# A change to a kernel

A Trainium2 kernel in raw Bass. Each change is traced through the code before it is run; then its result is given, and at the end why.

## The inputs

From the reference program:

~~~python
D_MODEL = 1024
BATCH = 1
SEQ = 512
DEPTH = 2
HEAD_DIM = 64
A_HEADS = 8
A_KV_HEADS = 2
B_HEADS = 8
B_KV_HEADS = 2
IDX_HEADS = 8
IDX_DIM = 64
WINDOW = 128
BLOCK = 128
TOPK_MAX = 256
ROPE_THETA = 10000.0
D_FF = ((-(-8 * D_MODEL // 3)) + 255) // 256 * 256
ALPHA = (2.0 * DEPTH) ** 0.25
BETA = (8.0 * DEPTH) ** -0.25
A_Q = A_HEADS * HEAD_DIM
A_KV = A_KV_HEADS * HEAD_DIM
B_Q = B_HEADS * HEAD_DIM
B_KV = B_KV_HEADS * HEAD_DIM
I_Q = IDX_HEADS * IDX_DIM
I_K = IDX_DIM
I_W = IDX_HEADS
_PIECES = [A_Q, A_KV, A_KV, B_Q, B_KV, B_KV, I_Q, I_K]
SPLITS = [int(v) for v in np.cumsum(_PIECES)]
D_IN = SPLITS[-1] + I_W
kernel_name = "hybrid_swa_sink_dsa_deepnorm_adaln"
_drawn_inputs = setup_inputs
def setup_inputs(seed: int = 0) -> dict:
    key = jax.random.key(seed)
    ks = jax.random.split(key, 20)
    f32 = jnp.float32
    nrm = lambda k, shape, s: jax.random.normal(k, shape, f32) * s
    x = nrm(ks[0], (BATCH, SEQ, D_MODEL), 1.0)
    c = nrm(ks[1], (BATCH, D_MODEL), 1.0)
    offset = jax.random.randint(ks[2], (BATCH, 1), 0, 1024, dtype=jnp.int32)
    positions = offset + jnp.arange(SEQ, dtype=jnp.int32)[None, :]
    w_ada = nrm(ks[3], (DEPTH, D_MODEL, 6 * D_MODEL), 0.5 * D_MODEL ** -0.5)
    b_ada = nrm(ks[4], (DEPTH, 6 * D_MODEL), 0.01)
    col_scale = np.ones((D_IN,), np.float32)
    col_scale[SPLITS[1]:SPLITS[2]] = BETA
    col_scale[SPLITS[4]:SPLITS[5]] = BETA
    w_in = nrm(ks[5], (DEPTH, D_MODEL, D_IN), D_MODEL ** -0.5) * jnp.asarray(col_scale)
    attn_sinks = nrm(ks[6], (DEPTH, A_HEADS), 1.0)
    g_a = 1.0 + nrm(ks[7], (DEPTH, A_Q), 0.02)
    g_b = 1.0 + nrm(ks[8], (DEPTH, B_Q), 0.02)
    w_o = nrm(ks[9], (DEPTH, A_Q + B_Q, D_MODEL), BETA * (A_Q + B_Q) ** -0.5)
    ln1_g = 1.0 + nrm(ks[10], (DEPTH, D_MODEL), 0.02)
    ln1_b = nrm(ks[11], (DEPTH, D_MODEL), 0.02)
    w_gate = nrm(ks[12], (DEPTH, D_MODEL, D_FF), D_MODEL ** -0.5)
    w_up = nrm(ks[13], (DEPTH, D_MODEL, D_FF), D_MODEL ** -0.5)
    w_down = nrm(ks[14], (DEPTH, D_FF, D_MODEL), BETA * D_FF ** -0.5)
    ln2_g = 1.0 + nrm(ks[15], (DEPTH, D_MODEL), 0.02)
    ln2_b = nrm(ks[16], (DEPTH, D_MODEL), 0.02)
    return {"x": x, "c": c, "positions": positions, "w_ada": w_ada, "b_ada": b_ada,
            "w_in": w_in, "attn_sinks": attn_sinks, "g_a": g_a, "g_b": g_b, "w_o": w_o,
            "ln1_g": ln1_g, "ln1_b": ln1_b, "w_gate": w_gate, "w_up": w_up, "w_down": w_down,
            "ln2_g": ln2_g, "ln2_b": ln2_b}
def setup_inputs(seed=0):
    import zlib
    import numpy as np
    out = dict(_drawn_inputs(seed))
    spreads = {}
    factors = {'attn_sinks': 4.013, 'g_a': 6.032, 'g_b': 5.72}
    for name, (base, spread) in spreads.items():
        noise = np.random.default_rng([zlib.crc32(name.encode()), seed]).standard_normal(out[name].shape)
        drawn = base * np.exp(spread * noise) if base else spread * noise
        out[name] = __import__('jax').numpy.asarray(drawn.astype(out[name].dtype))
    for name, factor in factors.items():
        out[name] = (out[name] * factor).astype(out[name].dtype)
    return out
~~~

## The kernel

This version passes the check below. Parts that the changes do not touch are left out, as marked.

~~~python
from contextlib import ExitStack
import numpy as np
import concourse.bass as bass
from concourse import mybir
F32 = mybir.dt.float32
F32R = mybir.dt.float32r
I32 = mybir.dt.int32
ALU = mybir.AluOpType
ACT = mybir.ActivationFunctionType
P = 128
D_MODEL, SEQ, DEPTH = 1024, 512, 2
HD = 64
HEADS = 8
# ... lines 14 to 20 left out
T = SEQ // P
KD = D_MODEL // P
# ... lines 23 to 28 left out
CP = tuple(KD // k for k in CK)
C0P = tuple(sum(CP[:c]) for c in range(5))
# ... lines 31 to 34 left out
RING = 4
# ... lines 36 to 40 left out
BANKS = {0: 0, 1: 4, 2: 0, 3: 0, WO0: 0, WO1: 4, DN00: 0, DN01: 4, DN10: 4, DN11: 0}
# ... lines 42 to 48 left out
QB_BANK = 5
# ... lines 50 to 59 left out
ASIDE_FROM = 3 * KD + 4
# ... lines 61 to 82 left out
def build_trunk(nc, x, c_col, positions, inv_freq, weights, w_ada, b_ada, b_gate, ln_col, ln_row, sinks, g_col, out):
    with ExitStack() as ctx:
        def sb(name, shape, dt=F32, on=ctx):
            return on.enter_context(nc.sbuf_tensor(name, shape, dt))
        def sem(name):
            return ctx.enter_context(nc.semaphore(name))
        bank = [ctx.enter_context(nc.psum_tensor(f"bank{i}", [P, 512], F32)) for i in range(8)]
# ... lines 90 to 96 left out
        ada_w = sb("ada_w", [P, RING, PW])
# ... lines 98 to 104 left out
        cos_t = sb("cos_t", [P, T, HD])
        sin_t = sb("sin_t", [P, T, HD])
# ... lines 107 to 112 left out
        nsink = sb("nsink", [P, DEPTH, HEADS])
# ... lines 114 to 126 left out
        with ExitStack() as att:
            pq = sb("pq", [P, 2, T, 512], on=att)
            pk = sb("pk", [P, T, 256], on=att)
            v_b = sb("v_b", [P, T, P + HD], on=att)
            v_a = sb("v_a", [P, T, P + HD], on=att)
# ... lines 132 to 139 left out
        angles = pq[:, 1, 0:2]
# ... lines 141 to 154 left out
        raw_in = [sem(f"raw_in{i}") for i in range(RING)]
        ada_first_in = [sem(f"ada_first_in{i}") for i in range(2 * KD)]
# ... lines 157 to 162 stand in the diff
        out_done = sem("out_done")
        consts = sem("consts")
# ... lines 165 to 173 left out
        h_hi = sem("h_hi")
        h_lo = sem("h_lo")
        proj_evac = sem("proj_evac")
# ... lines 177 to 179 left out
        roped = sem("roped")
# ... lines 181 to 183 left out
        rotated = sem("rotated")
# ... lines 185 to 212 left out
        ada_used = sem("ada_used")
# ... lines 214 to 217 left out
        mod_reduced = sem("mod_reduced")
# ... lines 219 to 238 left out
        def wait_phase(eng, l, q, t):
            if place(q, t) < T - 1:
                eng.wait_ge(tile_done, l * 33 + 3 * q + place(q, t) + 1)
            else:
                eng.wait_ge(piece_used, used(l, PHASES[q][0] + PHASES[q][1] - 1))
# ... lines 244 to 249 left out
        def parts_free(eng, stage, t):
            back = 2 if stage == 0 else 1
            if stage > 0 or t >= back:
                eng.wait_ge(h_hi, at_tile(stage, t) - back)
                eng.wait_ge(h_lo, at_tile(stage, t) - back)
        def at_tile(stage, t):
# ... lines 256 to 261 stand in the diff
            return 64 * l + 8 * u + h + 1
        def at_unit(l, u):
# ... lines 264 to 289 left out
        def rope_views(c, t):
            heads = (8, 4, 8, 2, 8)[c]
            v = pk[:, t, 0:heads * HD] if c in (1, 3) else pq[:, (c // 2) % 2, t, :]
# ... lines 293 to 306 stand in the diff
        block = ctx.enter_context(nc.Block())
        @block.sync
# ... lines 309 to 334 left out
        def _(pool):
            fetched = [2 * KD]
            def ada_fetch(upto):
                while fetched[0] < upto:
                    n = fetched[0]
                    pool.wait_ge(ada_used, n - RING + 1)
                    if n < 2 * KD + RING:
                        pool.wait_ge(mod_reduced, 2)
                    pool.dma_start(ada_w[:, n % RING, :], w_ada[n // KD, n % KD]).then_inc(ada_in[n % RING], 16)
                    fetched[0] += 1
            def rsqrt(l, r):
                n = rs_index(l, r)
                pool.wait_ge(rs_asked, n + 1)
# ... lines 348 to 356 stand in the diff
                pool.wait_ge(rotated, at_roped(l, c, t))
                rotate_sum(nc.gpsimd, c, t).then_inc(roped, 1)
            def gain(l, j):
                p = l * NP + WO_P + j
                pool.wait_ge(raw_in[p % RING], 16 * (p // RING + 1))
                for cols, g in gained(p):
                    m = nc.gpsimd.tensor_scalar(w_raw[:, p % RING, cols], w_raw[:, p % RING, cols], g, None, ALU.mult)
# ... lines 364 to 370 left out
            def affine(stage, t):
                pool.wait_ge(row_in, 32 * stage)
                pool.wait_ge(x_transposed, at_tile(stage, t))
                for half in range(2):
                    cols = slice(half * HALF, (half + 1) * HALF)
                    m = nc.gpsimd.tensor_tensor(xs[:, t, cols], xs[:, t, cols], g_row[:, cols], ALU.mult)
# ... lines 377 to 382 left out
            def ln_rows(stage):
                if stage > 1:
                    pool.wait_ge(affine_done, at_tile(stage - 2, T - 1))
                pool.dma_start(g_row[:], ln_row[stage - 1, 0:1, :].to_broadcast([P, D_MODEL])).then_inc(row_in, 16)
                pool.dma_start(b_row[:], ln_row[stage - 1, 1:2, :].to_broadcast([P, D_MODEL])).then_inc(row_in, 16)
# ... lines 388 to 407 left out
                    summed += 1
            for l in range(DEPTH):
# ... lines 410 to 429 stand in the diff
                    if i in ROPE_AT:
                        rope(l, 4, ROPE_AT.index(i))
                    if i == ROPE_AT[-1]:
                        pool.wait_ge(roped, at_roped(l, 4, T - 1))
                        pool.dma_start(scratch[:], b_gate[2 * l].to_broadcast([P, D_MODEL])).then_inc(gate_in[0], 16)
# ... lines 435 to 445 left out
                if l == 0:
# ... lines 447 to 453 left out
                    ada_fetch(6 * DEPTH * KD)
# ... lines 455 to 458 left out
        def _(pe):
# ... lines 460 to 467 left out
            def transpose_x(stage, t, b0):
# ... lines 469 to 471 left out
                else:
                    pe.wait_ge(xhat_ready, at_tile(stage - 1, t))
                if t >= 2:
                    pe.wait_ge(h_scaled_dve, scaled_dve(stage, t - 2))
                    pe.wait_ge(h_scaled_act, at_tile(stage, t - 2))
# ... lines 477 to 510 left out
            def accumulate(l, q, j0, j1, a_hi, a_lo, nk, width, wait_tile, wait_rows=None):
                p0, n = PHASES[q]
                for j in range(j0, j1):
# ... lines 514 to 517 left out
                    for t in range(T):
# ... lines 519 to 521 left out
                        for kk in range(nk):
                            k = j * nk + kk
                            cols = slice(kk * width, (kk + 1) * width)
                            m = split_product(bank[BANKS[q] + t][:, 0:width], a_hi[:, k, rows], a_lo[:, k, rows],
# ... lines 526 to 529 left out
                        elif j == n - 1:
                            m.then_inc(tile_done, 1)
            def finish_tile(l, q, t, a_hi, a_lo, wait_tile):
# ... lines 533 to 536 left out
                for j in range(n - 4, n):
# ... lines 538 to 540 left out
                    for kk in range(2):
                        k = 2 * j + kk
                        cols = slice(kk * 512, (kk + 1) * 512)
                        m = split_product(bank[BANKS[q] + t][:], a_hi[:, k, rows], a_lo[:, k, rows],
# ... lines 545 to 549 left out
            def project_first(l):
                p0, n = PHASES[0]
                def block(t, j):
# ... lines 553 to 555 left out
                    if j == 0:
                        pe.wait_ge(h_lo, at_tile(2 * l, t))
# ... lines 558 to 560 left out
                    for kk in range(CK[0]):
                        k = j * CK[0] + kk
                        cols = slice(kk * CW[0], (kk + 1) * CW[0])
                        m = split_product(bank[BANKS[0] + t][:], hT_hi[:, k, rows], hT_lo[:, k, rows],
# ... lines 565 to 567 left out
                    elif j == n - 1:
# ... lines 569 to 583 left out
            def project(l, c, j0, j1):
                def wait_tile(t):
                    if c == 1:
# ... lines 587 to 593 stand in the diff
                rows = slice(t * P, (t + 1) * P)
                for j in range(2, n):
# ... lines 596 to 598 left out
                    for kk in range(CK[2]):
                        k = j * CK[2] + kk
                        cols = slice(kk * CW[2], (kk + 1) * CW[2])
                        m = split_product(bank[BANKS[2] + t][:], hT_hi[:, k, rows], hT_lo[:, k, rows],
# ... lines 603 to 607 left out
            def project_keys(l, j, tiles):
                p = PHASES[3][0] + j
                s = slot(l, p)
                for t in tiles:
# ... lines 612 to 618 stand in the diff
                        cols = slice(kk * CW[3], (kk + 1) * CW[3])
                        m = split_product(bank[BANKS[3] + t][:, 0:CW[3]], hT_hi[:, k, rows], hT_lo[:, k, rows],
# ... lines 621 to 623 left out
                    elif j == CP[3] - 1:
                        m.then_inc(tile_done, 1)
            def wait_bank2(l, before):
                kind, n = before
                if kind == "y":
                    pe.wait_ge(yT_hi, at_unit(l, n))
                    pe.wait_ge(yT_lo, at_unit(l, n))
# ... lines 631 to 643 stand in the diff
                        pe.wait_ge(qk_ready, at_chunk(l, 2, 0))
                else:
# ... lines 646 to 650 left out
            def transpose_keys(l, c, t):
                pe.wait_ge(roped_dve, at_roped(l, c, t))
                if t == 0:
# ... lines 654 to 660 stand in the diff
            def index_scores(l, i, h0, h1):
                t = IDX_TILES[i]
                for h in range(h0, h1):
                    n = 24 * l + 8 * i + h
                    if i == 0 and h < 3:
                        pe.wait_ge(qk_ready, at_chunk(l, 1, 0))
                    elif i == 0 and h == 3:
                        pe.wait_ge(qk_ready, at_chunk(l, 1, T - 1))
# ... lines 669 to 671 left out
                    pe.matmul(index_bank(h)[:, 0:(t + 1) * P], qT[g:g + HD, 0, h // 2, t * P:(t + 1) * P],
                              kiT[g:g + HD, 0:(t + 1) * P], start=True, stop=True).then_inc(idx_scored, 1)
            def head_scores(l, u, h):
                kind, t = UNITS[u]
                lo, hi = keys_of(UNITS[u])
# ... lines 677 to 687 stand in the diff
                    pe.wait_ge(keys_zeroed, 2 * (l + 1))
                a = int(kind == "A")
# ... lines 690 to 701 left out
            def head_values(l, u, h):
                kind, t = UNITS[u]
                lo, hi = keys_of(UNITS[u])
                wait_pT(pe, l, u, h)
                if h == 0:
# ... lines 707 to 713 stand in the diff
                w = P if h < HEADS - 1 else HD
                for b in range(nb):
                    m = pe.matmul(bank[u % 2][:, h * HD:h * HD + w], pT[:, h % PT_RING, b * P:(b + 1) * P],
# ... lines 717 to 724 left out
            def project_qb(l, t, j):
                p = PHASES[4][0] + j
# ... lines 727 to 733 stand in the diff
                    k = j * CK[4] + kk
                    cols = slice(kk * CW[4], (kk + 1) * CW[4])
# ... lines 736 to 739 left out
                elif j == CP[4] - 1:
                    m.then_inc(tile_done, 1)
            def out_first(l, t):
# ... lines 743 to 746 left out
                elif t == 3:
# ... lines 748 to 784 left out
            def gate_up(l, g):
# ... lines 786 to 804 left out
                if g == 0:
                    for half in range(2):
                        pe.wait_ge(h_lo, at_tile(2 * l + 1, 2 * half + 1))
# ... lines 808 to 826 left out
            def down(l, g, half):
# ... lines 828 to 832 left out
                def wait_tile(t):
                    if q == DN00 and t == 0:
                        pe.wait_ge(h_scaled_dve, scaled_dve(2 * l + 1, T - 1))
                        pe.wait_ge(h_scaled_act, at_tile(2 * l + 1, T - 1))
                        pe.wait_ge(z_done, at_z(l, WO0, T - 1))
                    elif q == DN00 and t == T - 1:
                        pe.wait_ge(mod_taken, ADA_COLUMNS)
                    elif q in (DN01, DN11) and t == 0:
# ... lines 841 to 843 left out
                    elif q == DN10:
# ... lines 845 to 864 left out
            for l in range(DEPTH):
# ... lines 866 to 881 left out
                for t in range(T):
                    transpose_q(l, 2, t)
# ... lines 884 to 890 stand in the diff
                project_qb(l, 0, 2)
                attention(l)
# ... lines 893 to 918 left out
        def _(act):
            conv = [0]
            def convert(l, upto):
                while conv[0] < min(l * NP + upto, DEPTH * NP):
                    p = conv[0]
                    if WO_P <= p % NP < WO_P + 8:
                        act.wait_ge(weight_gained, 8 * l + p % NP - WO_P + 1)
                    else:
                        act.wait_ge(raw_in[p % RING], 16 * (p // RING + 1))
                    act.wait_ge(piece_used, p + 1)
                    nc.scalar.activation(w_hi[:, p % RING, :], w_raw[:, p % RING, :], ACT.Copy).then_inc(hi_ready, 1)
                    conv[0] += 1
            def build_h(stage, t, b0, upto):
                act.wait_ge(coef_ready, stage + 1)
                act.wait_ge(x_transposed, at_tile(stage, t))
# ... lines 934 to 937 left out
                elif t == 0 and stage > 0:
# ... lines 939 to 945 left out
                convert(stage // 2, upto)
                act.wait_ge(h_scaled_act, at_tile(stage, t))
                act.wait_ge(h_scaled_dve, scaled_dve(stage, t))
                nc.scalar.activation(hT_hi[:, :, t * P:(t + 1) * P],
                                     h_part(stage, t)[:].rearrange("p (k s) -> p k s", k=KD), ACT.Copy)\
                    .then_inc(h_hi, 1)
            def evacuate(l, c, t):
                wait_phase(act, l, c, t)
                src = bank[QB_BANK if c == 4 else BANKS[c] + t]
                if c in (0, 2, 4):
                    if l > 0 and c == 0:
                        act.wait_ge(qk_transposed, at_chunk(l - 1, 4, t))
                    elif l > 0 and c == 2:
                        act.wait_ge(p_transposed, 64 * l)
                    nc.scalar.activation(pq[:, (c // 2) % 2, t, :], src[:], ACT.Copy).then_inc(proj_evac, 1)
                elif c == 1:
                    if l > 0:
                        act.wait_ge(qk_transposed, at_chunk(l - 1, 3, t))
                    for d in range(2):
                        nc.scalar.activation(pk[:, t, d * HD:(d + 1) * HD], src[:, 0:HD], ACT.Copy)
                    nc.scalar.activation(pk[:, t, P:2 * P], src[:, HD:HD + P], ACT.Copy)
                    nc.scalar.activation(v_b[:, t, 0:P], src[:, HD + P:HD + 2 * P], ACT.Copy)
                    nc.scalar.activation(v_b[:, t, P:P + HD], src[:, HD + P:2 * HD + P], ACT.Copy)
                    nc.scalar.activation(wi[:, t, :], src[:, HD + 2 * P:HD + 2 * P + HEADS], ACT.Copy,
                                         scale=HEADS ** -0.5 * HD ** -0.5).then_inc(proj_evac, 1)
                else:
                    act.wait_ge(qk_transposed, at_chunk(l, 1, t))
                    nc.scalar.activation(pk[:, t, 0:P], src[:, 0:P], ACT.Copy)
                    nc.scalar.activation(v_a[:, t, 0:P], src[:, P:2 * P], ACT.Copy)
                    nc.scalar.activation(v_a[:, t, P:P + HD], src[:, P:P + HD], ACT.Copy).then_inc(proj_evac, 1)
            def copy_q(l, c, t):
                act.wait_ge(qk_transposed, at_chunk(l, c, t))
# ... lines 978 to 982 left out
            def copy_keys(l, c):
                act.wait_ge(qk_transposed, at_chunk(l, c, T - 1))
# ... lines 985 to 1027 left out
            def attention(l):
                for i in range(64 + LAG_SPLIT):
# ... lines 1030 to 1038 left out
                    if i - 1 in QB_STEPS[CP[4] - 1::CP[4]]:
                        evacuate(l, 4, QB_STEPS.index(i - 1) // CP[4])
# ... lines 1041 to 1045 left out
                    if i in WO_AT:
                        convert(l, WO_P + WO_AT.index(i) + 1)
            def feed(l, g):
# ... lines 1049 to 1051 left out
                with act.Fori(0, FG[g] // 2) as i:
                    for f in range(2):
# ... lines 1054 to 1061 left out
                        act.wait_ge(gu_ready, i * 2 + (f0 + f + 1 + 2))
                        nc.scalar.activation(gu_hi[:, bass.ds(i * 2 + f, 1), :], gu[:, f:f + 1, :], ACT.Copy)\
# ... lines 1064 to 1074 stand in the diff
            act.wait_ge(rope_table, 1)
            for n in SUM_FIRST[0] + SUM_FIRST[1]:
# ... lines 1077 to 1080 left out
            nc.scalar.activation(angles[:, 1, 0:256], angles[:, 1, 0:256], ACT.Sin).then_inc(rope_table, 1)
            convert(0, 1)
            for t in range(T):
                build_h(0, t, 4, (0, 3, 4, 4)[t])
            for l in range(DEPTH):
                for c in range(2):
# ... lines 1087 to 1093 stand in the diff
                for t in range(T):
                    copy_q(l, 0, t)
                convert(l, C0P[3] + 1)
                copy_keys(l, 1)
                for n in range(6):
                    for h in range(4):
                        relu(l, n // 2, 4 * (n % 2) + h)
                    if n == 0:
                        convert(l, C0P[3] + 2)
                    elif n <= T:
                        evacuate(l, 2, n - 1)
                convert(l, C0P[4] + 3)
                for t in range(T):
                    evacuate(l, 3, t)
                for t in range(T):
                    copy_q(l, 2, t)
                convert(l, C0P[4] + 4)
# ... lines 1111 to 1113 left out
                for t in range(T):
                    convert(l, WO_P + 4 + t + 1)
                for t in range(2):
                    build_h(2 * l + 1, t, 0, 0)
                convert(l, GU_P[0] + 3)
# ... lines 1119 to 1121 left out
                act.wait_ge(h_lo, at_tile(2 * l + 1, T - 1))
                act.wait_ge(h_hi, at_tile(2 * l + 1, T - 1))
                act.dma_start(scratch[:], b_gate[2 * l + 1].to_broadcast([P, D_MODEL])).then_inc(gate_in[1], 16)
                convert(l, GU_P[1] + 4)
                feed(l, 1)
                convert(l, NP)
                if l + 1 < DEPTH:
                    for t in range(2):
                        build_h(2 * l + 2, t, 4, 0)
                    convert(l + 1, 3)
# ... lines 1132 to 1134 left out
        def _(dve):
# ... lines 1136 to 1138 left out
            def step(ins):
                steps[0] += 1
                ins.then_inc(dve_step, 1)
                dve.wait_ge(dve_step, steps[0])
            def convert(l, upto):
                while conv[0] < min(l * NP + upto, DEPTH * NP):
                    p = conv[0]
                    dve.wait_ge(hi_ready, p + 1)
                    if WO_P + 4 <= p % NP < WO_P + 8:
                        dve.wait_ge(weight_gained, 8 * l + p % NP - WO_P + 1)
                        dve.wait_ge(lo_ready, p)
                    nc.vector.tensor_tensor(w_lo[:, p % RING, :], w_raw[:, p % RING, :],
                                            w_hi[:, p % RING, :].bitcast(F32), ALU.subtract).then_inc(lo_ready, 1)
                    conv[0] += 1
            def ada_group(g, k0=0, k1=KD):
                for k in range(k0, k1):
                    n = g * KD + k
                    if k > 0:
                        dve.wait_ge(ada_used, n)
# ... lines 1158 to 1165 stand in the diff
                        cols = slice(half * HALF, (half + 1) * HALF)
                        done = 8 * g + 2 * i + half
                        out = ada_acc[:, g, cols] if n == VECTOR_FIRST[g][-1] else bank[half][:]
                        c = cc[:, 1, n % KD:n % KD + 1]
                        if i == 0:
                            if g > 0:
                                dve.wait_ge(ada_half, 8)
                            m = nc.vector.tensor_scalar(out, first_ada[n][:, cols], c, None, ALU.mult)
                        else:
                            dve.wait_ge(ada_half, done - 1)
                            m = nc.vector.scalar_tensor_tensor(out=out, in0=first_ada[n][:, cols], scalar=c,
                                                               in1=bank[half][:], op0=ALU.mult, op1=ALU.add)
                        m.then_inc(ada_half, 1)
            def ada_piece(n, k, g):
                dve.wait_ge(ada_in[n % RING], 16 * ((n - 2 * KD) // RING + 1))
                acc = ada_acc[:, acc_of(g), :]
                if k == 0:
                    if g == 11:
                        dve.wait_ge(gt_spread, 2)
                    elif g >= 2:
                        dve.wait_ge(mod_reduced, min(g - 1, ADA_COLUMNS))
                    nc.vector.tensor_scalar(acc, ada_w[:, n % RING, :], cc[:, 1, 0:1], None, ALU.mult)\
                        .then_inc(ada_used, 1)
                else:
                    nc.vector.scalar_tensor_tensor(out=acc, in0=ada_w[:, n % RING, :], scalar=cc[:, 1, k:k + 1],
                                                   in1=acc, op0=ALU.mult, op1=ALU.add).then_inc(ada_used, 1)
# ... lines 1192 to 1196 left out
            def h_coefficients(stage):
# ... lines 1198 to 1200 left out
                nc.vector.scalar_tensor_tensor(out=hcoef[:, stage, 0, :], in0=sc, scalar=1.0,
                                               in1=lnc[:, stage, 0, :], op0=ALU.add, op1=ALU.mult)
                step(nc.vector.scalar_tensor_tensor(out=hcoef[:, stage, 1, :], in0=sc, scalar=1.0,
                                                    in1=lnc[:, stage, 1, :], op0=ALU.add, op1=ALU.mult))
# ... lines 1205 to 1216 left out
            def scale_h(stage, t, b0):
                dve.wait_ge(x_transposed, at_tile(stage, t))
                parts_free(dve, stage, t)
                for k in range(dve_chunks(stage, t)):
                    m = nc.vector.tensor_scalar(h_part(stage, t)[:, k * P:(k + 1) * P],
                                                bank[b0 + 2 * (t % 2)][:, k * P:(k + 1) * P],
                                                hcoef[:, stage, 0, k:k + 1], hcoef[:, stage, 1, k:k + 1],
                                                ALU.mult, ALU.add)
                m.then_inc(h_scaled_dve, 1)
            def split_h(stage, t):
                dve.wait_ge(h_hi, at_tile(stage, t))
                cols = slice(t * P, (t + 1) * P)
# ... lines 1229 to 1239 stand in the diff
                n = 24 * l + 8 * i + h
                dve.wait_ge(relu_done, n + 1)
# ... lines 1242 to 1244 left out
                if h == 0:
                    nc.vector.tensor_scalar(sc, part, weight, None, ALU.mult).then_inc(idx_acc, 1)
                else:
                    nc.vector.scalar_tensor_tensor(out=sc, in0=part, scalar=weight, in1=sc, op0=ALU.mult, op1=ALU.add)\
                        .then_inc(idx_acc, 1)
                dve.wait_ge(idx_acc, n + 1)
                if h == HEADS - 1:
                    own = scores[:, SC_AT[t] + t * P:SC_AT[t] + w]
                    step(nc.vector.tensor_tensor(own, own, band[:, P:2 * P], ALU.add))
# ... lines 1254 to 1273 left out
            def top_mask(t):
                sc = scores[:, SC_AT[t]:SC_AT[t] + (t + 1) * P]
                dve.wait_ge(dve_step, top_step[t])
                step(nc.vector.tensor_scalar(sc, sc, CUT, NEG, ALU.is_gt, ALU.mult))
            def mask_scores(l, u, h):
# ... lines 1279 to 1284 left out
                else:
                    dve.wait_ge(qk_transposed, at_chunk(l, 2, T - 1))
                if h == 0 and u >= 2:
                    dve.wait_ge(probs, at_head(l, u - 2, 7))
                if kind == "A":
                    mask = band[:] if t > 0 else band[:, P:2 * P]
                    start = nsink[:, l, h:h + 1]
# ... lines 1292 to 1294 left out
                nc.vector.tensor_tensor_reduce(out=prob[:, n % P_RING, 0:hi - lo], in0=s_bank(n)[:, 0:hi - lo],
                                               in1=mask, scale=-(HD ** -0.5), scalar=start, op0=ALU.add,
# ... lines 1297 to 1303 left out
            def sink_difference(l, u):
                dve.wait_ge(masked, at_head(l, u, 7))
                nc.vector.tensor_tensor(es[:, u % 2, :], nmax[:, u % 2, :], nsink[:, l, :], ALU.subtract)\
# ... lines 1307 to 1336 left out
            def residual(l, q, t, first):
# ... lines 1338 to 1340 left out
                if q == WO0 and l > 0:
                    dve.wait_ge(affine_done, at_tile(2 * l - 1, t))
# ... lines 1343 to 1357 left out
            def normalise(l, second, t):
                r = rs_index(l, 8 + 4 * second + t)
                dve.wait_ge(rs_done, r + 1)
                nc.vector.tensor_scalar(xs[:, t, :], xs[:, t, :], mean_var[:, t, 0:1], rs_out[:, r:r + 1],
                                        ALU.subtract, ALU.mult).then_inc(xhat_ready, 1)
            def output_tile(t):
# ... lines 1364 to 1372 left out
                for half in range(2):
                    cols = slice(half * HALF, (half + 1) * HALF)
                    nc.vector.scalar_tensor_tensor(out=xs[:, t, cols], in0=xs[:, t, cols],
                                                   scalar=rs_out[:, r:r + 1], in1=b_row[:, cols],
                                                   op0=ALU.mult, op1=ALU.add).then_inc(out_ready, 1)
# ... lines 1378 to 1399 left out
            def affine(stage, t):
                dve.wait_ge(row_in, 32 * stage)
                dve.wait_ge(x_transposed, at_tile(stage, t))
                step(nc.vector.tensor_tensor(xs[:, t, :], xs[:, t, :], g_row[:], ALU.mult))
                nc.vector.tensor_tensor(xs[:, t, :], xs[:, t, :], b_row[:], ALU.add).then_inc(affine_done, 1)
                dve.wait_ge(affine_done, at_tile(stage - 1, t))
# ... lines 1406 to 1436 left out
            def rope_signs():
                dve.wait_ge(rope_table, 2)
                s = angles[:, 1, 0:128].rearrange("p (t d) -> p t d", t=T)
                c = angles[:, 1, 128:256].rearrange("p (t d) -> p t d", t=T)
                nc.vector.tensor_scalar(sin_t[:, :, 0:32], s, -1.0, None, ALU.mult)
                nc.vector.tensor_copy(sin_t[:, :, 32:64], s)
                nc.vector.tensor_copy(cos_t[:, :, 0:32], c)
                nc.vector.tensor_copy(cos_t[:, :, 32:64], c).then_inc(tables_ready, 1)
                dve.wait_ge(tables_ready, 1)
            def attention(l):
                for i in range(64 + LAG_SPLIT):
# ... lines 1448 to 1468 left out
                    if i in ASIDE_AT and l == 0:
                        n = ASIDE_FROM + ASIDE_AT.index(i)
                        ada_group(n // KD, n % KD, n % KD + 1)
                conv[0] += 4
            def feed(l, g):
# ... lines 1474 to 1482 left out
                def ada_pieces(i, acc, k0, k1):
                    for k in range(k0, k1):
                        n = 4 * KD + k
                        dve.wait_ge(ada_in[n % RING], i * (16 * KD // RING) + 16 * ((n - 2 * KD) // RING + 1))
                        if k == 0:
                            m = nc.vector.tensor_scalar(acc, ada_w[:, n % RING, :], cc[:, 1, 0:1], None, ALU.mult)
                        else:
                            dve.wait_ge(ada_used, i * KD + n)
                            m = nc.vector.scalar_tensor_tensor(out=acc, in0=ada_w[:, n % RING, :],
                                                               scalar=cc[:, 1, k:k + 1], in1=acc,
                                                               op0=ALU.mult, op1=ALU.add)
                        m.then_inc(ada_used, 1)
                for i0, i1 in ((0, 1), (1, 5), (5, 6)) if with_ada else ((0, FG[g] // 2),):
                    with dve.Fori(i0, i1) as i:
                        for f in range(2):
# ... lines 1498 to 1502 left out
                            nc.vector.tensor_tensor(gu[:, f, :], bank[GU_BANK[g] + 2 * f + 1][:], silu_g[:, f, :],
                                                    ALU.mult).then_inc(gu_ready, 1)
# ... lines 1505 to 1511 left out
                        if with_ada and i1 == 5:
                            dve.wait_ge(mod_reduced, i + 4)
                            nc.vector.tensor_tensor(mod[:, bass.ds(i + 4, 1), :],
                                                    bank[3][:, 0:KD].unsqueeze(1),
# ... lines 1516 to 1520 left out
            dve.wait_ge(consts, 4)
            nc.vector.sem_inc(ada_used, 2 * KD)
# ... lines 1523 to 1533 stand in the diff
                    convert(0, 1)
                if t == 1:
                    convert(0, 3)
# ... lines 1537 to 1552 stand in the diff
                    ada_group(3, 0, 2)
                convert(l, C0P[2] + 2)
                if l == 0:
                    ada_group(3, 2, 4)
                for t in range(T):
                    rope(l, 1, t)
                convert(l, C0P[3])
                for n in range(6):
                    for h in range(4):
# ... lines 1562 to 1568 stand in the diff
                top_rounds(0, EARLY_ROUNDS)
                convert(l, C0P[4] + 4)
                if l == 0:
# ... lines 1572 to 1575 left out
                convert(l, WO_P + 8)
# ... lines 1577 to 1588 left out
                convert(l, DN_P[0] + 5)
                take_gate(l, 1, 4)
                for t in range(2, T):
                    affine(2 * l + 1, t)
                    convert(l, DN_P[0] + 4 + t)
                for half in range(2):
                    q = DN00 + half
# ... lines 1596 to 1606 stand in the diff
                convert(l, NP)
                if l + 1 < DEPTH:
# ... lines 1609 to 1614 left out
def weight_pieces(w_in, w_o, w_gate, w_up, w_down):
# ... lines 1616 to 1621 left out
    for c, w in enumerate(chunks):
        for j in range(CP[c]):
            for kk in range(CK[c]):
                k = j * CK[c] + kk
                out[:, C0P[c] + j, :, kk * CW[c]:(kk + 1) * CW[c]] = w[:, k * P:(k + 1) * P]
    for half in range(2):
# ... lines 1628 to 1648 left out
def kernel(x, c, positions, w_ada, b_ada, w_in, attn_sinks, g_a, g_b, w_o,
# ... lines 1650 to 1655 left out
    (x, c, positions, w_ada, b_ada, w_in, attn_sinks, g_a, g_b, w_o, ln1_g, ln1_b, w_gate, w_up, w_down,
     ln2_g, ln2_b) = map(np.asarray, (x, c, positions, w_ada, b_ada, w_in, attn_sinks, g_a, g_b, w_o, ln1_g,
# ... lines 1658 to 1663 left out
    before = np.concatenate([np.stack([one, zero])[None], rows[:-1]])
    arrays = {
        "x": x.reshape(T, P, D_MODEL),
        "c_col": columns(c[0]),
        "positions": positions.reshape(T, P).T,
        "inv_freq": (ROPE_THETA ** (-np.arange(HD // 2) / (HD // 2))).astype(np.float32)[None],
# ... lines 1670 to 1688 left out
~~~

## The check

Each version is built for the chip and then run in the instruction-level simulator with its race detector on. The run must end, and the outputs must be finite and agree with the reference within bounds. A version can fail by a data race, a semaphore race, a deadlock, NaN or inf, wrong values, a read of memory that it has not written, or a refusal by the build. The simulator fills memory that was never written with NaN and refuses most reads of bytes that still belong to an earlier tile.

## Change 1, to the kernel above

~~~diff
--- before.py
+++ after.py
@@ -157,6 +157,7 @@
         ada_in = [sem(f"ada_in{i}") for i in range(RING)]
         x_in = [sem(f"x_in{i}") for i in range(T)]
         small_in = sem("small_in")
+        pos_in = sem("pos_in")
         row_in = sem("row_in")
         c_in = sem("c_in")
         out_ready = sem("out_ready")
@@ -256,6 +257,8 @@
             return T * stage + t + 1
         def at_chunk(l, c, t):
             return 20 * l + 4 * c + t + 1
+        def at_evac(l, c, t):
+            return at_chunk(l, c, t) - T
         def at_roped(l, c, t):
             return (12 * l if c % 2 == 0 else 8 * l) + 4 * (c // 2) + t + 1
         def at_head(l, u, h):
@@ -293,14 +296,15 @@
             parts = scratch if c % 2 == 0 else gt_row
             return heads, [a.rearrange("p (h d) -> p h d", h=heads)
                            for a in (v, parts[:, 0:heads * HD], parts[:, 512:512 + heads * HD])]
-        def rotate(engine, c, t):
+        def rotate(engine, c, t, src=None):
             heads, (v, a, b) = rope_views(c, t)
-            n = HD // 2
-            def over_heads(table, d0, d1):
-                return table[:, t, d0:d1].unsqueeze(1).to_broadcast([P, heads, d1 - d0])
-            engine.tensor_tensor(b[:, :, 0:n], v[:, :, n:HD], over_heads(sin_t, 0, n), ALU.mult)
-            engine.tensor_tensor(b[:, :, n:HD], v[:, :, 0:n], over_heads(sin_t, n, HD), ALU.mult)
-            return engine.tensor_tensor(a, v, over_heads(cos_t, 0, HD), ALU.mult)
+            if src is not None:
+                v = src[:].rearrange("p (h d) -> p h d", h=heads)
+            def over_heads(table):
+                return table[:, t, :].unsqueeze(1).to_broadcast([P, heads, HD])
+            halves = [x.rearrange("p h (two n) -> p h two n", two=2) for x in (v, b, over_heads(sin_t))]
+            engine.tensor_tensor(halves[1], halves[0][:, :, ::-1, :], halves[2], ALU.mult)
+            return engine.tensor_tensor(a, v, over_heads(cos_t), ALU.mult)
         def rotate_sum(engine, c, t):
             _, (v, a, b) = rope_views(c, t)
             return engine.tensor_tensor(v, a, b, ALU.add)
@@ -348,9 +352,7 @@
                 nc.gpsimd.tensor_tensor(rs_out[:, n:n + 1], rs_in[:, n:n + 1], minus_half[:], ALU.pow)\
                     .then_inc(rs_done, 1)
             def rope(l, c, t):
-                pool.wait_ge(proj_evac, at_chunk(l, c, t))
-                if c == 0 and t == 0:
-                    pool.wait_ge(h_lo, at_tile(2 * l, T - 1))
+                pool.wait_ge(proj_evac, at_evac(l, c, t))
                 if at_roped(l, c, t) > 1:
                     pool.wait_ge(roped, at_roped(l, c, t) - 1)
                 rotate(nc.gpsimd, c, t).then_inc(rotated, 1)
@@ -410,20 +412,22 @@
                 if l == 0:
                     ada_fetch(2 * KD + 4 + RING)
                     pool.wait_ge(tables_ready, 1)
-                for t in range(T):
-                    rope(l, 0, t)
-                    if l == 0:
-                        ada_fetch(3 * KD + t + 1)
+                if l == 0:
+                    ada_fetch(3 * KD + 4)
+                else:
+                    for t in range(T):
+                        rope(l, 0, t)
                 pool.wait_ge(roped, at_roped(l, 0, T - 1))
                 for g in range(KV_HEADS):
                     other = slice((1 - g) * HD, (2 - g) * HD)
                     nc.gpsimd.memset(kT[other, :, g, :], 0.0).then_inc(keys_zeroed, 1)
                     pool.wait_ge(keys_zeroed, 2 * l + g + 1)
                 if l == 0:
-                    ada_fetch(ASIDE_FROM + RING)
-                    pool.wait_ge(small_in, 16 * 6)
+                    pool.wait_ge(small_in, 16 * 4)
                 for t in range(T):
                     rope(l, 2, t)
+                    if l == 0:
+                        ada_fetch(ASIDE_FROM + t + 1)
                 for i in range(64 + LAG_ROOT):
                     if i in ASIDE_AT and l == 0:
                         ada_fetch(ASIDE_FROM + RING + ASIDE_AT.index(i) + 1)
@@ -587,7 +591,10 @@
                         pe.wait_ge(h_scaled_dve, scaled_dve(2 * l, T - 1))
                         pe.wait_ge(h_scaled_act, at_tile(2 * l, T - 1))
                     else:
-                        pe.wait_ge(proj_evac, at_chunk(l, (None, None, 0, 2, 3)[c], t))
+                        if l == 0:
+                            pe.wait_ge(rotated, at_roped(l, 0, t))
+                        else:
+                            pe.wait_ge(proj_evac, at_evac(l, 0, t))
                 accumulate(l, c, j0, j1, hT_hi, hT_lo, CK[c], CW[c], wait_tile)
             def finish_queries(l, t):
                 p0, n = PHASES[2]
@@ -612,7 +619,7 @@
                     if t == 0:
                         wait_piece(l, p)
                     if j == 0:
-                        pe.wait_ge(proj_evac, at_chunk(l, 2, t))
+                        pe.wait_ge(proj_evac, at_evac(l, 2, t))
                     rows = slice(t * P, (t + 1) * P)
                     for kk in range(CK[3]):
                         k = j * CK[3] + kk
@@ -631,13 +638,13 @@
                 elif kind == "qb":
                     pe.wait_ge(qk_ready, at_chunk(l, 4, n))
                 else:
-                    pe.wait_ge(proj_evac, at_chunk(l, 3, T - 1))
+                    pe.wait_ge(proj_evac, at_evac(l, 3, T - 1))
                     if l == 0:
                         pe.wait_ge(mod_taken, 3)
             def transpose_q(l, c, t, before=None):
                 pe.wait_ge(roped, at_roped(l, c, t))
                 if c == 0:
-                    pe.wait_ge(proj_evac, at_chunk(l, 1, t))
+                    pe.wait_ge(proj_evac, at_evac(l, 1, t))
                 elif c == 2:
                     pe.wait_ge(idx_acc, 24 * (l + 1))
                     if t == T - 1:
@@ -654,7 +661,7 @@
                     if c == 1:
                         pe.wait_ge(qk_ready, at_chunk(l, 0, 1))
                     else:
-                        pe.wait_ge(proj_evac, at_chunk(l, 3, 0))
+                        pe.wait_ge(proj_evac, at_evac(l, 3, 0))
                 for j, b in enumerate((4, 5) if c == 1 else (0,)):
                     m = pe.transpose(bank[b][:, t * P:(t + 1) * P], pk[:, t, j * P:(j + 1) * P], ident[:])
                 m.then_inc(qk_transposed, 1)
@@ -677,11 +684,11 @@
                 n = 8 * u + h
                 if n < 2:
                     pe.wait_ge(qk_ready, at_chunk(l, 3, T - 1))
-                    pe.wait_ge(proj_evac, at_chunk(l, 3, T - 1))
+                    pe.wait_ge(proj_evac, at_evac(l, 3, T - 1))
                 else:
                     pe.wait_ge(masked, at_head(l, u, h) - (2 if n < QB_FREE else 3))
                 if n == QB_FREE:
-                    pe.wait_ge(proj_evac, at_chunk(l, 4, T - 1))
+                    pe.wait_ge(proj_evac, at_evac(l, 4, T - 1))
                 if kind == "B" and h == 0:
                     pe.wait_ge(qk_ready, at_chunk(l, 4, t))
                 if n == 0:
@@ -707,7 +714,7 @@
                     if u >= 2:
                         pe.wait_ge(y_ready, at_unit(l, u - 2))
                     else:
-                        pe.wait_ge(proj_evac, at_chunk(l, 3, T - 1))
+                        pe.wait_ge(proj_evac, at_evac(l, 3, T - 1))
                 v = v_a if kind == "A" else v_b
                 g = 64 * (h % 2)
                 nb = (hi - lo) // P
@@ -727,7 +734,7 @@
                 if t == 0:
                     wait_piece(l, p)
                 if j == 0 and t > 0:
-                    pe.wait_ge(proj_evac, at_chunk(l, 4, t - 1))
+                    pe.wait_ge(proj_evac, at_evac(l, 4, t - 1))
                 rows = slice(t * P, (t + 1) * P)
                 s = slot(l, p)
                 for kk in range(CK[4]):
@@ -884,7 +891,7 @@
                 for j in range(2):
                     project_qb(l, 0, j)
                 if l == 0:
-                    pe.wait_ge(proj_evac, at_chunk(l, 3, 2))
+                    pe.wait_ge(proj_evac, at_evac(l, 3, 2))
                     reduce_mod(2, 2)
                 for t in range(T):
                     transpose_keys(l, 3, t)
@@ -1064,11 +1071,11 @@
                             .then_inc(gu_hi_ready, 1)
                 conv[0] += 4 * (FG[g] // 2)
             act.dma_start(cc[:, 0, :], c_col).then_inc(c_in, 16)
+            act.dma_start(angles[:, 0, 0:32], inv_freq.to_broadcast([P, 32])).then_inc(pos_in, 16)
+            act.dma_start(angles[:, 0, 32:36].bitcast(I32), positions).then_inc(pos_in, 16)
             for dst, src in ((modb[:], b_ada), (lnc[:], ln_col), (gcol[:], g_col)):
                 act.dma_start(dst, src).then_inc(small_in, 16)
             act.dma_start(nsink[:], sinks.to_broadcast([P, DEPTH, HEADS])).then_inc(small_in, 16)
-            act.dma_start(angles[:, 0, 0:32], inv_freq.to_broadcast([P, 32])).then_inc(small_in, 16)
-            act.dma_start(angles[:, 0, 32:36].bitcast(I32), positions).then_inc(small_in, 16)
             act.wait_ge(c_in, 16)
             nc.scalar.activation(cc[:, 1, :], cc[:, 0, :], ACT.Silu).then_inc(rope_table, 1)
             nc.scalar.sem_inc(gate_read, 2)
@@ -1087,7 +1094,8 @@
                     if c == 1:
                         convert(l, C0P[2] + 2)
                     for t in range(T):
-                        evacuate(l, c, t)
+                        if (l, c) != (0, 0):
+                            evacuate(l, c, t)
                         if c == 0 and t == 1:
                             convert(l, C0P[1] + 2)
                     convert(l, C0P[c + 1] + 3 + c)
@@ -1158,8 +1166,8 @@
                     ada_piece(n, k, g)
             def first_vector(g):
                 for i, n in enumerate(VECTOR_FIRST[g]):
-                    if (g, i) == (0, 3):
-                        dve.wait_ge(small_in, 16 * 6)
+                    if (g, i) == (0, 1):
+                        dve.wait_ge(pos_in, 16 * 2)
                         rope_tables()
                     dve.wait_ge(ada_first_in[n], 16)
                     for half in range(2):
@@ -1229,11 +1237,21 @@
                 nc.vector.tensor_tensor(hT_lo[:, :, cols], h_part(stage, t)[:].rearrange("p (k s) -> p k s", k=KD),
                                         hT_hi[:, :, cols].bitcast(F32), ALU.subtract).then_inc(h_lo, 1)
             def rope(l, c, t):
-                dve.wait_ge(proj_evac, at_chunk(l, c, t))
+                dve.wait_ge(proj_evac, at_evac(l, c, t))
                 if at_roped(l, c, t) > 1:
                     dve.wait_ge(roped_dve, at_roped(l, c, t) - 1)
                 step(rotate(nc.vector, c, t))
                 rotate_sum(nc.vector, c, t).then_inc(roped_dve, 1)
+            def rope_direct(t):
+                wait_phase(dve, 0, 0, t)
+                if t == 0:
+                    dve.wait_ge(h_hi, at_tile(0, T - 1))
+                    dve.wait_ge(h_lo, at_tile(0, T - 1))
+                else:
+                    dve.wait_ge(roped, at_roped(0, 0, t) - 1)
+                rotate(nc.vector, 0, t, bank[BANKS[0] + t]).then_inc(rotated, 1)
+                dve.wait_ge(rotated, at_roped(0, 0, t))
+                rotate_sum(nc.vector, 0, t).then_inc(roped, 1)
             def add_index_head(l, i, h):
                 t = IDX_TILES[i]
                 w = (t + 1) * P
@@ -1523,11 +1541,12 @@
             dve.wait_ge(rope_table, 1)
             first_vector(0)
             first_vector(1)
-            dve.wait_ge(small_in, 16 * 6)
+            dve.wait_ge(small_in, 16 * 4)
             take_mod(0, 2)
+            rope_signs()
+            step(nc.vector.tensor_scalar(nsink[:], nsink[:], -1.0, None, ALU.mult))
             take_mod(1, 3)
             h_coefficients(0)
-            rope_signs()
             for t in range(T):
                 scale_h(0, t, 4)
                 if t == 0:
@@ -1537,16 +1556,21 @@
                 split_h(0, t)
                 if t == 1:
                     convert(0, 4)
-            step(nc.vector.tensor_scalar(nsink[:], nsink[:], -1.0, None, ALU.mult))
             for l in range(DEPTH):
                 convert(l, 4)
                 if l == 0:
+                    for t in range(2):
+                        rope_direct(t)
+                    convert(l, C0P[1] + 1)
                     ada_group(2, 0, 2)
-                    convert(l, C0P[1] + 1)
+                    convert(l, C0P[1] + 2)
+                    for t in range(2, T):
+                        rope_direct(t)
+                    convert(l, C0P[1] + 3)
                     ada_group(2, 2, 4)
-                    convert(l, C0P[1] + 2)
+                    convert(l, C0P[1] + 4)
                     ada_group(2, 4, 6)
-                    convert(l, C0P[1] + 4)
+                    convert(l, C0P[2] + 1)
                     ada_group(2, 6, 8)
                 convert(l, C0P[2] + 1)
                 if l == 0:
@@ -1562,7 +1586,11 @@
                         add_index_head(l, n // 2, 4 * (n % 2) + h)
                     if n < 2:
                         convert(l, C0P[3] + n + 1)
+                    elif l == 0 and n >= 3:
+                        ada_group(3, n - 3, n - 2)
                 convert(l, C0P[4] + 2)
+                if l == 0:
+                    ada_group(3, 3, 4)
                 for t in range(T):
                     rope(l, 3, t)
                 convert(l, C0P[4] + 3)
@@ -1596,11 +1624,13 @@
                     convert(l, PHASES[q][0] + PHASES[q][1] + (3, 2)[half])
                     for t in range(T):
                         residual(l, q, t, True)
-                    if l == 0:
-                        ada_group(10 + half)
+                    if (l, half) == (0, 0):
+                        ada_group(10)
                 convert(l, GU_P[1] + 4)
                 feed(l, 1)
                 convert(l, DN_P[1] + 5)
+                if l == 0:
+                    ada_group(11)
                 for t in range(T):
                     convert(l, DN_P[1] + 5 + t)
                     residual(l, DN10, t, False)
~~~

### Trace

1. The hunks in order.
- New semaphore `pos_in`.
- New `at_evac` = `at_chunk` - 4.
- `rotate` becomes two instructions with an optional PSUM source. It touches `scratch`, `gt_row` and the tables.
- Pool `rope` waits `at_evac` and drops its `h_lo` wait.
- Pool no longer ropes (0,0). It fetches ada pieces to 28, then one piece after each `rope(0, 2, t)`. Its `small_in` wait is 64.
- PE `project` waits `rotated` in layer 0. The other `proj_evac` waits move to `at_evac`.
- ACT loads the position inputs on `pos_in` and skips `evacuate(0,0,t)`.
- DVE runs `rope_tables` earlier and gains `rope_direct`, which reads banks 0 to 3. `rope_signs` and the `nsink` negation move up, and `ada_group(2, ...)` is respaced.
- DVE's score loop gains `ada_group(3, n - 3, n - 2)` for n = 3, 4, 5, followed by `ada_group(3, 3, 4)`. `ada_group(11)` moves after `feed(l, 1)`.

2. Counts of `proj_evac`. Layer 0 now makes 16 increments. `evacuate(0,1,t)` is the first to count, giving t+1, and `at_evac(0,1,t)` = 0+4+t+1-4 = t+1. At layer 1, c = 0, `at_evac` is 20+t+1-4 = 17+t, which matches 16 earlier increments. The printed waits are consistent.

3. `rope_direct` on data. `rotate(nc.vector, 0, t, bank[BANKS[0] + t])` reads bank t after `wait_phase(dve, 0, 0, t)`. DVE may read PSUM, and each instruction has only one PSUM tensor, because the tables are in SBUF. Does `scratch` still hold an h part? For t = 0 the waits `h_hi` 4 and `h_lo` 4 cover all tiles. For t > 0, `roped` >= t closes reuse of the parts. The sum reads them after `rotated` >= t+1. Pool's own use of `scratch` follows `pool.wait_ge(roped, at_roped(l, 0, T - 1))`, value 4. PE overwrites bank t for c = 2 after `rotated` >= t+1; the DVE queue is strict FIFO, so the first of the two reads is done as well. That access is ordered.

4. Can DVE block PE? `convert(l, 4)` precedes `rope_direct`. Phase 0 has CP[0] = 4 pieces if CK[0] is 2, which the spacing of the converts implies. PE then needs nothing more from DVE to finish phase 0, since all `split_h` calls are done. No cycle appears.

5. Tables. The loads left on `small_in` are modb, lnc, gcol and nsink, 4 x 16 = 64, matching `16 * 4`. `pos_in` gets 32, matching `16 * 2`. The `nsink` negation comes after the wait of 64. The reversed view `[:, :, ::-1, :]` swaps halves: b's low half gets v's high half times `sin_t[0:32]`, the same products as before.

6. The ada stream up to group 3. `ada_used` starts at 16 through `sem_inc(ada_used, 2 * KD)`, and each `ada_piece` adds 1. Pool's fetch of n waits `ada_used` >= n-3. Group 2 (n = 16..23) brings the count to 24. Pool reaches `ada_fetch(3 * KD + 4)`, that is n = 24..27 in slots 0..3; the last needs `ada_used` >= 24, which is met. This part does not stall.

7. Which calls now handle group 3? The kernel has `ada_group(3, 0, 2)`, `convert(l, C0P[2] + 2)`, then `if l == 0: ada_group(3, 2, 4)` ahead of `rope(l, 1, t)`. Is there a hunk that deletes them? The hunk `-1537,16 +1556,21` ends at old line 1552, `if l == 0:`, and the next starts at old 1562 = new 1586. Both give an offset of 24, so nothing between them changed. The old calls stay and consume n = 24..27, taking `ada_used` to 28. The score loop then runs k = 0, 1, 2 again at n = 3, 4, 5, and `ada_group(3, 3, 4)` runs k = 3 again. Group 3 pieces 0..3 are processed twice.

8. What does the second k = 0 read? `ada_piece(24, 0, 3)` waits `ada_in[0]` >= 16*((24-16)//4+1) = 48, already met by piece 24's load. It reads `ada_w[:, 0, :]`. Meanwhile Pool, after `rope(0, 2, 0)`, calls `ada_fetch(ASIDE_FROM + 0 + 1)` = 29, so it loads piece n = 28 into slot 28 % 4 = 0 after waiting `ada_used` >= 25. That was met in the first pass. Does `rope(0, 2, 0)` order the DMA after the second read? It needs `proj_evac` >= 5, from `evacuate(l, 2, 0)`, which ACT issues at its n = 1. DVE's repeated read comes at its n = 3, and nothing printed makes Pool wait for it. Nor does DVE wait for `ada_in[0]` = 64. The DMA write of slot 0 and the DVE read of slot 0 are unordered.

9. Later trips. Slots 1, 2 and 3 repeat this with n = 29, 30, 31, whose fetch waits are 26, 27, 28, all met by the first pass. After the repeats `ada_used` is 32 rather than 28. Pool's fetch of n = 32 waits `ada_used` >= 29, which the repeated k = 0 meets while piece 28 is still unread, so slot 0 can be overwritten early as well. That also puts two loads on `ada_in[0]` in flight, a semaphore hazard; the Trainium skill's DMA page says two DMAs sharing a semaphore can satisfy a wait with mixed engine completions. It comes later.

10. Accumulator. The repeated k = 0 is a `tensor_scalar` that restarts `acc`. If all repeats read the old pieces, the sum would come out right; if they read 28..31, group 3's modulation is wrong. Values therefore depend on timing, but the missing order does not.

11. `ada_group(11)` after `feed(l, 1)`: Pool's last fetches n = 92..95 wait on its pieces. PE's order there is left out, so no verdict rests on it.

12. Weighing. The double group-3 run is present on every schedule. Its first consequence is a DMA write to `ada_w` slot 0 with no order against DVE's repeated read. Semaphore mixing on `ada_in` and wrong modulation follow later. The forecast is a data race on `ada_w`.

Verdict before the run: it fails with a data race (chance of passing: 4 in 100).

### Result

The version failed with a data race.

~~~text
RaceCondition: Single-core race (core 0)
READ(ada_w) without proper synchronization with prior op WRITE(ada_w) that updates ada_in0 to 64, but this READ only waited on ada_in0 >= 48. The prior op is SDMA packets on SWDGE queue 0 (qPoolDynamic) engines 0,1,2,3,4,5,6,7,8,9,10,11,12,13,14,15 (#12 on engine 0).
Prior Instruction I-209 :  PL DMACopy wait:S[ada_used]>=25 out=[dt.float32@ada_w_set:[[4096, 128], [1, 1024]]] in=[dt.float32@in_w_ada_set+3670016:[[1024, 128], [1, 1024]]] queue=qPoolDynamic mode=Copy oob_is_err=True cce_op=AluOpType.bypass single_packet=False ant_dge_precooked=False  update:S[ada_in0]+=16
Current Instruction I-8366 : DVE TensorScalarPtr wait:S[mod_reduced]>=2 out=[dt.float32@ada_acc_set+1024:[[2048, 128], [1, 1024]]] in=[dt.float32@ada_w_set:[[4096, 128], [1, 1024]], dt.float32@cc_set+8:[[16, 128], [1, 1]]] op0=AluOpType.mult reverse0=False op1=AluOpType.bypass reverse1=False apply_transpose=False is_tensor_scalar_addr=False is_scalar_tensor_tensor=False is_tensor_tensor_scan=False negate_second_output=False  update:S[ada_used]++1
~~~

## Trying a fix

Steps 7 and 8 found it: the READ I-8366, which waited on `ada_in0` >= 48, is the repeated k = 0 of group 3, and I-209, which brings `ada_in0` to 64, is the load of piece 28. The repair must leave one pass.

~~~diff
--- before.py
+++ after.py
@@ -1574,9 +1574,5 @@
                     ada_group(2, 6, 8)
                 convert(l, C0P[2] + 1)
-                if l == 0:
-                    ada_group(3, 0, 2)
                 convert(l, C0P[2] + 2)
-                if l == 0:
-                    ada_group(3, 2, 4)
                 for t in range(T):
                     rope(l, 1, t)
~~~

The score loop and the `ada_group(3, 3, 4)` after it now take pieces 24 to 27 once, and `ada_used` goes from 24 to 28, so the fetches of 28 to 31, waiting for 25 to 28, follow the reads of their slots. Pool now stalls between its `rope(0, 2, t)` calls until DVE reaches n = 3, 4, 5; the printed `transpose_q` wait for `idx_acc` 24 makes a cycle unlikely. The moved `ada_group(11)` and left-out `proj_evac` or `small_in` waits remain the main risk. Chance of passing: 77 in 100.

The patched version failed with a data race.

~~~text
RaceCondition: Single-core race (core 0)
WRITE(scratch) without proper synchronization with prior op READ(scratch) which is DVE instruction #753, but this WRITE is only synchronized with DVE instructions through #752.
Prior Instruction I-9635 : DVE TensorTensor wait:S[h_hi]>=12 out=[dt.float32r@hT_lo_set+384:[[4096, 128], [512, 8], [1, 128]]] in=[dt.float32@scratch_set:[[1024, 128], [1, 1024]], dt.float32@hT_hi_set+384:[[4096, 128], [512, 8], [1, 128]]] op=AluOpType.subtract  update:S[h_lo]++1
Current Instruction I-446 :  PL TensorTensor wait:S[roped]>=12 out=[dt.float32@scratch_set+512:[[1024, 128], [1, 512]]] in=[dt.float32@pq_set+32:[[4096, 128], [64, 8], [-32, 2], [1, 32]], dt.float32@sin_t_set:[[256, 128], [0, 8], [1, 64]]] op=AluOpType.mult 
~~~

### A second try, on top of the first

The first fault is gone: the `ada_w` race no longer shows, and one that it hid now does. I-9635 is the `split_h` subtraction of layer 1: `h_hi` >= 12 is `at_tile(2, 3)`, and `scratch` is its `h_part`. I-446 is the first product of Pool's `rope(1, 0, 0)`: `roped` >= 12 is `at_roped(1, 0, 0) - 1`, and it writes `scratch` from column 512. Its other wait, `proj_evac` >= 17, needs only tile 0 of phase 0, so it leaves DVE's read for tile 3 open; the message counts DVE instructions through #752, while the read is #753. The change removed Pool's `h_lo` wait. `rope_direct` took over that order for layer 0 alone. The repair must supply `h_lo` >= `at_tile(2, 3)` = 12 before the rotation, for which the old wait in `rope` is the place. DVE's own `rope`, for c = 1 and 3, has its parts in `gt_row`, not in `scratch`.

~~~diff
--- before.py
+++ after.py
@@ -354,4 +354,6 @@
             def rope(l, c, t):
                 pool.wait_ge(proj_evac, at_evac(l, c, t))
+                if c == 0 and t == 0:
+                    pool.wait_ge(h_lo, at_tile(2 * l, T - 1))
                 if at_roped(l, c, t) > 1:
                     pool.wait_ge(roped, at_roped(l, c, t) - 1)
~~~

`split_h` raises `h_lo` to 12 when its read of `scratch` completes, and it follows ACT's `h_hi` 12, so both engines are done with the part before Pool writes. DVE's splits need nothing from this rope, so no deadlock should arise; the count is reached before layer 1's next stage. The run got as far as layer 1, which clears much of the risk. What remains is a later fault, in layer 1 or around the moved `ada_group(11)`. Chance of passing: 88 in 100.

The patched version passed the check.

The pass confirms both patches together in the simulator; neither the move of `ada_group(11)` nor any other hunk was tested alone, and the patched version was not run on a chip. The patch cures both faults. It restores the dropped `h_lo` wait, so Pool's first c = 0 rope in layer 1 cannot overlap the `split_h` that still reads `scratch`. The `else` branch before Pool's `rope(l, 0, t)` would also hold that wait.

## Why change 1 failed

The deciding rule is in the code: each fetched piece may raise `ada_used` only once, after its last read, because that count frees its slot. Before the change only the two older calls consumed group 3's first four pieces, so each increment stood for the finished read of a new piece.

The second fault has the rule of a shared buffer: Pool may write `scratch` only after the last `split_h` of the stage has read it. Before the change the `h_lo` wait in Pool's `rope` supplied that in both layers.

A chip would be harmed by the first fault too (not run). The Trainium skill's DMA page orders data only by the full completion count, so DVE may read old, mixed or new weights. New weights for k = 0 to 3 give a wrong group 3.

The trace in hindsight. The forecast was right, by the real cause. Step 7 decided it: equal line offsets of 24 show that the old calls stay. Step 8 gave the message's 25, 48, 64 and slot 0.

Step 11 is false: "Pool's last fetches n = 92..95 wait on its pieces". Their thresholds are 89 to 92. With the surplus of 4 from step 9, `ada_used` stands at 92 before group 11, so all are already met; the words fit only a version without the repeat.

Step 1 lists the `h_lo` wait that Pool's `rope` drops, but no step judges it. Step 3 covers `scratch` only for layer 0: in layer 1 Pool's own `rope(l, 0, t)` writes `scratch` before the wait on `roped` that the step names. The second run showed the race in layer 1, which the first message had hidden, and the patched version restores the wait.

Step 4 rested on a guessed `CK[0]`, and step 11 on left-out lines. The early fetch of piece 32 (step 9) and the wrong modulation (step 10) were not shown by a run. The patched version has neither, since both need the repeat. Its pass also bears out `rope_direct` in the simulator.

To carry over. When calls that consume ring slots are moved, check that the old calls are deleted, and count the consumer semaphore: a repeated consumer waits for an old load value while its own earlier increments have already released the slot. When a wait is dropped because one layer no longer needs it, check the other layers.
